# A change to a kernel

A Trainium2 kernel in Tile. Each change is traced through the code before it is run; then its result is given, and at the end why.

## The inputs

From the reference program:

~~~python
D_MODEL = 1024
BATCH = 1
SEQ = 256
DEPTH = 2
N_MIXERS = 2
N_A_LAYERS = (DEPTH + 1) // 2
N_B_LAYERS = DEPTH // 2
D_FF = ((8 * D_MODEL // 3 + 127) // 128) * 128
CHUNK = 128
A_DIM = 2 * D_MODEL
A_HEADS = 8
A_HEAD_DIM = A_DIM // A_HEADS
POOL_WINDOWS = (2, 4, 8, 16)
B_GROUPS = len(POOL_WINDOWS)
B_DIM = D_MODEL
B_GROUP_DIM = B_DIM // B_GROUPS
EPS = 1e-6
kernel_name = "hybrid_sgu_pool_macaron"
_first_inputs = setup_inputs
_narrow_inputs = setup_inputs
_drawn_inputs = setup_inputs
def setup_inputs(seed: int = 0) -> dict:
    key = jax.random.key(seed)
    ks = jax.random.split(key, 16)
    f32 = jnp.float32
    nrm = lambda k, shape, fan_in: jax.random.normal(k, shape, f32) * (fan_in ** -0.5)
    gain = lambda k, shape: 1.0 + 0.02 * jax.random.normal(k, shape, f32)
    return {
        "x": jax.random.normal(ks[0], (BATCH, SEQ, D_MODEL), f32),
        "ffn_norm": gain(ks[1], (DEPTH, 2, D_MODEL)),
        "ffn_w_in": nrm(ks[2], (DEPTH, 2, D_MODEL, 2 * D_FF), D_MODEL),
        "ffn_w_out": nrm(ks[3], (DEPTH, 2, D_FF, D_MODEL), D_FF),
        "mix_norm": gain(ks[4], (DEPTH, D_MODEL)),
        "a_w_in": nrm(ks[5], (N_A_LAYERS, D_MODEL, 2 * A_DIM), D_MODEL),
        "a_v_norm": gain(ks[6], (N_A_LAYERS, A_DIM)),
        "a_w_s": nrm(ks[7], (N_A_LAYERS, A_HEADS, CHUNK, CHUNK), CHUNK),
        "a_b_s": 1.0 + 0.02 * jax.random.normal(ks[8], (N_A_LAYERS, A_HEADS, CHUNK), f32),
        "a_w_out": nrm(ks[9], (N_A_LAYERS, A_DIM, D_MODEL), A_DIM),
        "b_w_in": nrm(ks[10], (N_B_LAYERS, D_MODEL, B_DIM), D_MODEL),
        "b_w_grp": nrm(ks[11], (N_B_LAYERS, B_GROUPS, B_GROUP_DIM, B_GROUP_DIM), B_GROUP_DIM),
        "b_scale": gain(ks[12], (N_B_LAYERS, B_DIM)),
        "b_w_out": nrm(ks[13], (N_B_LAYERS, B_DIM, D_MODEL), B_DIM),
        "final_norm": gain(ks[14], (D_MODEL,)),
    }
def setup_inputs(seed=0):
    import zlib
    import numpy as np
    out = dict(_first_inputs(seed))
    spreads = {}
    factors = {'ffn_norm': 3.848,
     'mix_norm': 3.021,
     'a_v_norm': 7.393,
     'a_b_s': 5.636,
     'b_scale': 5.43,
     'final_norm': 2.873}
    for name, (base, spread) in spreads.items():
        noise = np.random.default_rng([zlib.crc32(name.encode()), seed]).standard_normal(out[name].shape)
        drawn = base * np.exp(spread * noise) if base else spread * noise
        out[name] = __import__('jax').numpy.asarray(drawn.astype(out[name].dtype))
    for name, factor in factors.items():
        out[name] = (out[name] * factor).astype(out[name].dtype)
    return out
def setup_inputs(seed=0):
    out = dict(_narrow_inputs(seed))
    wider = {'a_v_norm': 4.45, 'a_b_s': 4.11, 'b_scale': 5.43, 'final_norm': 3.24}
    for name, times in wider.items():
        mean = out[name].mean()
        out[name] = (mean + times * (out[name] - mean)).astype(out[name].dtype)
    return out
def setup_inputs(seed=0):
    import zlib
    import numpy as np
    out = dict(_drawn_inputs(seed))
    spreads = {}
    factors = {}
    for name, (base, spread) in spreads.items():
        noise = np.random.default_rng([zlib.crc32(name.encode()), seed]).standard_normal(out[name].shape)
        drawn = base * np.exp(spread * noise) if base else spread * noise
        out[name] = __import__('jax').numpy.asarray(drawn.astype(out[name].dtype))
    for name, factor in factors.items():
        out[name] = (out[name] * factor).astype(out[name].dtype)
    return out
~~~

## The kernel

This version passes the check below. Lines that stand in the diff are not repeated here, as marked.

~~~python
import math
from contextlib import ExitStack
import numpy as np
import concourse.bass as bass
import concourse.tile as tile
from concourse import mybir
from concourse.masks import make_identity
from concourse._compat import with_exitstack
F32 = mybir.dt.float32
F32R = mybir.dt.float32r
AF = mybir.ActivationFunctionType
ALU = mybir.AluOpType
P = 128
D = 1024
S = 256
FF = 2816
DEPTH = 2
EPS = 1e-6
NT = S // P
KD = D // P
A_DIM = 2 * D
HEADS = 8
HD = A_DIM // HEADS
WINDOWS = (2, 4, 8, 16)
NG = len(WINDOWS)
GD = D // NG
NCH = FF // 256
NA = 2 * A_DIM // 512
GELU_C = math.sqrt(2.0 / math.pi)
# ... lines 30 to 42 stand in the diff
    mix_norm: bass.AP,
    a_w_in: bass.AP,
    a_v_norm: bass.AP,
    a_ws: bass.AP,
    a_bs: bass.AP,
    a_w_out: bass.AP,
    b_w_in: bass.AP,
    b_w_grp: bass.AP,
    b_scale: bass.AP,
    b_w_out: bass.AP,
    final_norm: bass.AP,
    band: bass.AP,
    inv_cnt: bass.AP,
    out: bass.AP,
):
    nc = tc.nc
    V, A, G, PE = nc.vector, nc.scalar, nc.gpsimd, nc.tensor
    const = ctx.enter_context(tc.tile_pool(name="const", bufs=1))
# ... lines 61 to 119 stand in the diff
        return o
    def scaled(a, b, name):
# ... lines 122 to 209 stand in the diff
        gs, gT, rh, r2 = {}, {}, {}, {}
        def use(c, t, ps):
# ... lines 212 to 239 stand in the diff
        G.dma_start(bs, a_bs[j])
        G.affine_select(
# ... lines 242 to 257 stand in the diff
                V.tensor_tensor(s2, ms, q, op=ALU.add)
                ms = s2
            hr2 = tiny.tile([P, 1], F32, name="hr2")
# ... lines 261 to 349 stand in the diff
                c, cs = g // 2, slice((g % 2) * 256 + m * P, (g % 2) * 256 + (m + 1) * P)
                PE.matmul(ps[:, m, :], lhsT=ph[c, 0][:, cs], rhs=bm[g][:, 0:S], start=True, stop=False)
# ... lines 352 to 365 stand in the diff
                    base = g * 512 + k * 256 + m * P
                    w_h, w_l = gh[:, base:base + P], gl[:, base:base + P]
                    mm3(ps[:, m, :], w_h, w_l, pool[g][0][:, k, :], pool[g][1][:, k, :], k == 0, k == 1)
            h, l = g_tile("gh"), g_tile("gl")
# ... lines 370 to 420 stand in the diff
    t = np.arange(S)
    for g, w in enumerate(WINDOWS):
        cnt = np.minimum(t + 1, w)
        inv[g] = (1.0 / cnt).astype(np.float32)
        s = np.arange(S)[:, None]
        full = ((s <= t[None]) & (s > t[None] - w)).astype(np.float32)
        full -= np.diag(cnt).astype(np.float32)
        m[:, g, :S] = full[:P]
        m[:, g, S:] = full[P:, P:]
    return m, inv.reshape(-1)
def _layout(inputs):
# ... lines 432 to 437 stand in the diff
    def rows(w, n):
        k = w.shape[-2] // 256
        return w.reshape(n, k, 2, P, D).transpose(0, 1, 3, 2, 4).reshape(n, k, P, 2048)
    def cols(w):
        n, c = w.shape[0], w.shape[-1] // 512
        return w.reshape(n, 2, 4, P, c, 512).transpose(0, 4, 1, 3, 2, 5).reshape(n, c, 2, P, 2048)
    o["ffn_w_out"] = rows(a["ffn_w_out"], 2 * DEPTH)
    o["mix_norm"] = a["mix_norm"]
    w = a["a_w_in"]
    o["a_w_in"] = cols(np.concatenate([w[..., A_DIM:], w[..., :A_DIM]], axis=-1))
    o["a_v_norm"] = a["a_v_norm"]
    o["a_w_s"] = a["a_w_s"].transpose(0, 3, 1, 2)
    o["a_b_s"] = a["a_b_s"].transpose(0, 2, 1)
    o["a_w_out"] = rows(a["a_w_out"], a["a_w_out"].shape[0])
    o["b_w_in"] = cols(a["b_w_in"])
    n = a["b_w_grp"].shape[0]
    o["b_w_grp"] = a["b_w_grp"].reshape(n, NG, 2, P, GD).transpose(0, 3, 1, 2, 4).reshape(n, P, 2048)
    o["b_scale"] = a["b_scale"].reshape(n, KD, P).transpose(0, 2, 1)
    o["b_w_out"] = rows(a["b_w_out"], n)
    o["final_norm"] = a["final_norm"]
    o["band"], o["inv_cnt"] = _band()
    return {k: np.ascontiguousarray(v) for k, v in o.items()}
def kernel(**inputs):
    import concourse.bacc as _bacc
    from concourse.bass_utils import run_bass_kernel_spmd as _run
    nc = _bacc.Bacc("TRN2", target_bir_lowering=False, num_devices=1)
    arrays, args = {}, []
    for name, a in _layout(inputs).items():
# ... lines 466 to 472 stand in the diff
~~~

## The check

Each version is built for the chip and then run in the instruction-level simulator with its race detector on. The run must end, and the outputs must be finite and agree with the reference within bounds. A version can fail by a data race, a semaphore race, a deadlock, NaN or inf, wrong values, a read of memory that it has not written, or a refusal by the build. The simulator fills memory that was never written with NaN and refuses most reads of bytes that still belong to an earlier tile. Tile gives a tile its slot at its first write; tiles of one tag take their slots in the order in which the code first writes them, while other ready work may be reordered; a deadlock over slots is found when the kernel is built.

## Change 1, to the kernel above

~~~diff
--- before.py
+++ after.py
@@ -30,13 +30,14 @@
 RAW_BUFS = 2
 W_BUFS = 5
 LAG = 2
-TURN = 5
-T2K = 9
+PACE = 3
+T2K = 8
 @with_exitstack
 def trunk_kernel(
     ctx: ExitStack,
     tc: tile.TileContext,
     x_in: bass.AP,
+    ffn_norm0: bass.AP,
     ffn_norm: bass.AP,
     ffn_w_in: bass.AP,
     ffn_w_out: bass.AP,
@@ -61,59 +62,122 @@
     rawp = ctx.enter_context(tc.tile_pool(name="rawp", bufs=RAW_BUFS))
     wp = ctx.enter_context(tc.tile_pool(name="wp", bufs=W_BUFS))
     hp = ctx.enter_context(tc.tile_pool(name="hp", bufs=1))
-    gp = ctx.enter_context(tc.tile_pool(name="gp", bufs=22))
+    gp = ctx.enter_context(tc.tile_pool(name="gp", bufs=24))
     tmp = ctx.enter_context(tc.tile_pool(name="tmp", bufs=2))
     tiny = ctx.enter_context(tc.tile_pool(name="tiny", bufs=4))
     pm = ctx.enter_context(tc.tile_pool(name="pm", bufs=6, space=bass.MemoryType.PSUM))
     pt = ctx.enter_context(tc.tile_pool(name="pt", bufs=2, space=bass.MemoryType.PSUM))
     x = [const.tile([P, D], F32, name=f"x{t}") for t in range(NT)]
-    for t in range(NT):
-        nc.sync.dma_start(x[t], x_in[t * P:(t + 1) * P, :])
     ident = const.tile([P, P], F32, name="ident")
-    make_identity(nc, ident)
     neg_half = const.tile([P, 1], F32, name="neg_half")
-    G.memset(neg_half, -0.5)
+    gcol = const.tile([P, KD], F32, name="gcol")
+    fl = "p k t -> p (k t)"
     def f32(ap):
         return ap.bitcast(F32)
-    def load_raw(src):
-        raw = rawp.tile([P, 2048], F32, name="raw", tag="raw")
-        nc.sync.dma_start(raw, src)
-        return raw
-    def load(src):
-        raw = load_raw(src)
-        hi = wp.tile([P, 2048], F32R, name="whi", tag="whi")
-        lo = wp.tile([P, 2048], F32R, name="wlo", tag="wlo")
-        for h in range(2):
-            c = slice(h * 1024, (h + 1) * 1024)
-            A.copy(hi[:, c], raw[:, c])
-            V.tensor_tensor(lo[:, c], raw[:, c], f32(hi[:, c]), op=ALU.subtract)
-        return hi, lo
-    def load_gain(src):
-        g = tmp.tile([P, D], F32, name="gain", tag="gain")
-        G.dma_start(g, src.partition_broadcast(P))
-        return g
+    def t2k(name):
+        return tmp.tile([P, 512], F32, name=name, tag="t2k", bufs=T2K)
+    def g_tile(name, cols=None):
+        return gp.tile(cols or [P, 2, S], F32R, name=name, tag="g2k")
     pending = []
-    in_pending = [False]
+    state = {"in": False, "cool": 0, "hush": 0, "loaded": 0, "unit": 0, "piece": 0, "taken": 0, "free": 0}
     def later(n, fn):
         pending.append([n, fn])
     def tick(flush=False):
-        if in_pending[0]:
+        if state["in"]:
             return
-        in_pending[0] = True
+        state["in"] = True
         for p in pending:
             p[0] -= 1
+        state["cool"] -= 1
+        state["hush"] -= 1
         while True:
             due = [p for p in pending if flush or p[0] <= 0]
             if not due:
                 break
             pending.remove(due[0])
             due[0][1]()
-        in_pending[0] = False
+        pump()
+        state["in"] = False
     def mm3(acc, ah, al, bh, bl, start, stop):
         PE.matmul(acc, lhsT=ah, rhs=bh, start=start, stop=False)
         PE.matmul(acc, lhsT=ah, rhs=bl, start=False, stop=False)
         PE.matmul(acc, lhsT=al, rhs=bh, start=False, stop=stop)
         tick()
+    units = []
+    for i in range(DEPTH):
+        j = i // 2
+        units += [ffn_w_in[2 * i, c, u] for c in range(NCH) for u in range(2)]
+        units += [ffn_w_out[2 * i, u] for u in range(NCH)]
+        if i % 2 == 0:
+            units += [a_w_in[j, c, u] for c in range(NA) for u in range(2)]
+            units += [a_w_out[j, u] for u in range(A_DIM // 256)]
+        else:
+            units += [b_w_in[j, 0, u] for u in range(2)] + [b_w_grp[j]]
+            units += [b_w_in[j, 1, u] for u in range(2)]
+            units += [b_w_out[j, u] for u in range(4)]
+        units += [ffn_w_in[2 * i + 1, c, u] for c in range(NCH) for u in range(2)]
+        units += [ffn_w_out[2 * i + 1, u] for u in range(NCH)]
+    raws, ws_ = {}, {}
+    def fetch(parts=1):
+        n = state["loaded"]
+        if n == len(units):
+            return
+        state["loaded"] += 1
+        raws[n] = rawp.tile([P, 2048], F32, name="raw", tag="raw")
+        w = 2048 // parts
+        for q in range(parts):
+            nc.sync.dma_start(raws[n][:, q * w:(q + 1) * w], units[n][:, q * w:(q + 1) * w])
+    def pieces(n):
+        return 4 if n < 2 else 2
+    def split_piece(now=False):
+        n, q = state["unit"], state["piece"]
+        if q == 0:
+            ws_[n] = tuple(wp.tile([P, 2048], F32R, name=f"w{e}", tag=f"w{e}") for e in ("hi", "lo"))
+        (hi, lo), raw = ws_[n], raws[n]
+        w = 2048 // pieces(n)
+        c = slice(q * w, (q + 1) * w)
+        A.copy(hi[:, c], raw[:, c])
+        last = q + 1 == pieces(n)
+        state["unit"], state["piece"] = (n + 1, 0) if last else (n, q + 1)
+        def low():
+            V.tensor_tensor(lo[:, c], raw[:, c], f32(hi[:, c]), op=ALU.subtract)
+            if last:
+                fetch()
+        lows.append(low)
+        later(2, lambda: run_lows(low))
+        if now:
+            run_lows(low)
+    lows = []
+    def run_lows(upto):
+        while upto in lows:
+            lows.pop(0)()
+    def ahead():
+        return state["unit"] < min(len(units), state["free"] + W_BUFS)
+    def pump():
+        if state["cool"] <= 0 and state["hush"] <= 0 and ahead():
+            split_piece()
+            state["cool"] = PACE
+    def take():
+        n = state["taken"]
+        state["taken"] += 1
+        while state["unit"] <= n:
+            assert state["unit"] < state["free"] + W_BUFS
+            split_piece()
+            forced.append(n)
+        if lows and state["unit"] - n < 2:
+            run_lows(lows[-1])
+        return (n,) + ws_[n]
+    done, forced = set(), []
+    def release(w):
+        def f():
+            done.add(w[0])
+            while state["free"] in done:
+                state["free"] += 1
+        later(1, f)
+    def load_gain(src):
+        g = tmp.tile([P, D], F32, name="gain", tag="gain")
+        G.dma_start(g, src.partition_broadcast(P))
+        return g
     def rsqrt(ms, tag):
         o = tiny.tile([P, 1], F32, name=tag, tag=tag, bufs=2)
         G.tensor_tensor(o, ms, neg_half, op=ALU.pow)
@@ -122,88 +186,108 @@
         o = tiny.tile([P, 1], F32, name=name)
         V.tensor_scalar(o, a, b, None, op0=ALU.mult)
         return o
-    def split(ps, hi, lo):
+    def split(ps, hi, lo, gap=1):
         A.copy(hi, ps)
-        V.tensor_tensor(lo, ps, f32(hi), op=ALU.subtract)
-    def rstd(t):
-        parts = []
-        for h in range(2):
-            c = slice(h * 512, (h + 1) * 512)
-            sq = tmp.tile([P, 512], F32, name="sq", tag="t2k", bufs=T2K)
-            a = tiny.tile([P, 1], F32, name="ssq", bufs=6)
-            A.activation(sq, x[t][:, c], AF.Square, scale=1.0 / 32.0, accum_out=a)
-            parts.append(a)
+        low = lambda: V.tensor_tensor(lo, ps, f32(hi), op=ALU.subtract)
+        if gap:
+            later(gap, low)
+        else:
+            low()
+    def square(t, c):
+        sq = t2k("sq")
+        a = tiny.tile([P, 1], F32, name="ssq", bufs=6)
+        A.activation(sq[:, :c.stop - c.start], x[t][:, c], AF.Square, scale=1.0 / 32.0, accum_out=a)
+        return a
+    def rstd(t, parts):
         ms = tiny.tile([P, 1], F32, name="ms")
         V.tensor_scalar(ms, parts[0], parts[1], EPS, op0=ALU.add, op1=ALU.add)
         return rsqrt(ms, f"rstd{t}")
     def norm_T(gain):
-        hh = [hp.tile([P, KD, P], F32R, name=f"hh{t}", tag=f"hh{t}") for t in range(NT)]
-        hl = [hp.tile([P, KD, P], F32R, name=f"hl{t}", tag=f"hl{t}") for t in range(NT)]
-        hT = [[hh[t], hl[t], None] for t in range(NT)]
+        hT = [[None, None, None] for _ in range(NT)]
+        ssq = {0: [], 1: []}
+        def tiles(t, h):
+            if h == 0:
+                for e, n in enumerate(("hh", "hl")):
+                    hT[t][e] = hp.tile([P, KD, P], F32R, name=f"{n}{t}", tag=f"{n}{t}")
+            return hT[t][:2]
+        def stat(t, h):
+            ssq[t].append(square(t, slice(h * 512, (h + 1) * 512)))
+            if h == 1:
+                later(2, lambda: hT[t].__setitem__(2, rstd(t, ssq[t])))
+        def first(t, h):
+            ps = pt.tile([P, 512], F32, name="tp", tag="tp")
+            for e in range(4):
+                k = 4 * h + e
+                PE.transpose(ps[:, e * P:(e + 1) * P], x[t][:, k * P:(k + 1) * P], ident)
+            hh, hl = tiles(t, h)
+            for e in range(4):
+                k = 4 * h + e
+                p_, g_ = ps[:, e * P:(e + 1) * P], gcol[:, k:k + 1]
+                A.activation(hh[:, k, :], p_, AF.Copy, scale=g_)
+                V.scalar_tensor_tensor(hl[:, k, :], p_, g_, f32(hh[:, k, :]), op0=ALU.mult, op1=ALU.subtract)
         def half(t, h):
             c = slice(h * 512, (h + 1) * 512)
-            xs = tmp.tile([P, 512], F32, name="xs", tag="t2k", bufs=T2K)
-            V.tensor_tensor(xs, x[t][:, c], gain[:, c], op=ALU.mult)
+            xs = t2k("xs")
+            V.tensor_tensor(xs, x[t][:, c], gain[0][:, c], op=ALU.mult)
+            state["hush"] = 4
             def turn():
                 ps = pt.tile([P, 512], F32, name="tp", tag="tp")
                 for k in range(4):
                     PE.transpose(ps[:, k * P:(k + 1) * P], xs[:, k * P:(k + 1) * P], ident)
                 ks = slice(4 * h, 4 * h + 4)
-                fl = "p k t -> p (k t)"
-                split(ps, hh[t][:, ks, :].rearrange(fl), hl[t][:, ks, :].rearrange(fl))
-                if h == 1:
-                    hT[t][2] = rstd(t)
-            later(TURN + 2 * h, turn)
-        return half, hT
-    def proj_in(units, hT, use):
-        for c in range(len(units)):
-            w = [load(u) for u in units[c]]
+                hh, hl = tiles(t, h)
+                split(ps, hh[:, ks, :].rearrange(fl), hl[:, ks, :].rearrange(fl))
+                later(2, lambda: stat(t, h))
+            later(3, turn)
+        return half, first, stat, hT
+    def proj_in(chunks, hT, use, first=False):
+        for c in range(chunks):
+            w = []
             for t in range(NT):
                 ps = pm.tile([P, 512], F32, name="mm", tag="mm")
                 for k in range(KD):
-                    wh, wl = w[k // 4]
+                    if len(w) <= k // 4:
+                        w.append(take())
+                    _, wh, wl = w[k // 4]
                     cs = slice((k % 4) * 512, (k % 4 + 1) * 512)
                     mm3(ps, hT[t][0][:, k, :], hT[t][1][:, k, :], wh[:, cs], wl[:, cs], k == 0, k == KD - 1)
+                    if t == NT - 1 and k % 4 == 3:
+                        release(w[k // 4])
                 use(c, t, ps)
-    def proj_out(units, lhs, scale, half, tail=False):
-        n = len(units)
-        acc = [[pm.tile([P, 512], F32, name="mm", tag="mm") for _ in range(2)] for _ in range(NT)]
+    def proj_out(n, lhs, scale, half, tail=False):
+        segs = [[slice(0, 512), slice(512, 1024)] for _ in range(NT)]
+        if tail:
+            segs[-1][1:] = [slice(512, 768), slice(768, 1024)]
+        acc = [[pm.tile([P, 512], F32, name="mm", tag="mm")[:, 0:c.stop - c.start] for c in s_] for s_ in segs]
         w = []
-        def part(u, t, hs=(0, 1)):
-            hi, lo = w[u]
+        def part(u, t, h):
+            while len(w) <= u:
+                w.append(take())
+            _, hi, lo = w[u]
+            c = segs[t][h]
             for j in range(2):
-                for h in hs:
-                    ah, al = lhs(2 * u + j, t)
-                    cs = slice(j * 1024 + h * 512, j * 1024 + (h + 1) * 512)
-                    mm3(acc[t][h], ah, al, hi[:, cs], lo[:, cs], u == 0 and j == 0, u == n - 1 and j == 1)
-        def finish(t, hs=(0, 1)):
-            for h in hs:
-                c = slice(h * 512, (h + 1) * 512)
+                ah, al = lhs(2 * u + j, t)
+                cs = slice(j * 1024 + c.start, j * 1024 + c.stop)
+                mm3(acc[t][h], ah, al, hi[:, cs], lo[:, cs], u == 0 and j == 0, u == n - 1 and j == 1)
+        for u in range(n - LAG):
+            for t in range(NT):
+                for h in range(len(segs[t])):
+                    part(u, t, h)
+            release(w[u])
+        for t in range(NT):
+            for h, c in enumerate(segs[t]):
+                for u in range(n - LAG, n):
+                    part(u, t, h)
+                    if t == NT - 1 and c.stop == D:
+                        release(w[u])
                 V.scalar_tensor_tensor(x[t][:, c], acc[t][h], scale(t), x[t][:, c], op0=ALU.mult, op1=ALU.add)
                 half(t, h)
-        for u in range(n - LAG):
-            w.append(load(units[u]))
-            for t in range(NT):
-                part(u, t)
-        for u in range(n - LAG, n):
-            w.append(load(units[u]))
-            part(u, 0)
-        finish(0)
-        for hs in ((0,), (1,)) if tail else ((0, 1),):
-            for u in range(n - LAG, n):
-                part(u, 1, hs)
-            finish(1, hs)
-    def norm_after(gain_src):
-        return norm_T(load_gain(gain_src))
-    def g_tile(name):
-        return gp.tile([P, 2, S], F32R, name=name, tag="g2k")
     def transpose_pair(srcs):
         ps = pt.tile([P, 2, S], F32, name="tp", tag="tp")
         for t in range(NT):
             for j in range(2):
                 PE.transpose(ps[:, j, t * P:(t + 1) * P], srcs[t][:, j * P:(j + 1) * P], ident)
         hi, lo = g_tile("gh"), g_tile("gl")
-        fl = "p k t -> p (k t)"
         split(ps.rearrange(fl), hi.rearrange(fl), lo.rearrange(fl))
         return hi, lo
     def ffn(i, hT, half, tail=False):
@@ -212,28 +296,26 @@
             if c == 0:
                 r = hT[t][2]
                 rh[t], r2[t] = scaled(r, 0.5, f"rh{t}"), scaled(r, r, f"r2{t}")
-            th = tmp.tile([P, 256], F32, name="th", tag="c1k", bufs=4)
+            th = tmp.tile([P, 256], F32, name="th", tag="c1k", bufs=2)
             A.activation(th, ps[:, 0:256], AF.Tanh, scale=rh[t])
-            s = tmp.tile([P, 256], F32, name="s", tag="c1k", bufs=4)
-            V.scalar_tensor_tensor(s, th, 1.0, ps[:, 0:256], op0=ALU.add, op1=ALU.mult)
-            g = tmp.tile([P, 256], F32, name="g", tag="g1k", bufs=4)
-            V.scalar_tensor_tensor(g, s, r2[t], ps[:, 256:512], op0=ALU.mult, op1=ALU.mult)
-            gs[c, t] = g
+            def mul():
+                s = tmp.tile([P, 256], F32, name="s", tag="c1k", bufs=2)
+                V.scalar_tensor_tensor(s, th, 1.0, ps[:, 0:256], op0=ALU.add, op1=ALU.mult)
+                g = tmp.tile([P, 256], F32, name="g", tag="g1k", bufs=4)
+                V.scalar_tensor_tensor(g, s, r2[t], ps[:, 256:512], op0=ALU.mult, op1=ALU.mult)
+                gs[c, t] = g
+            later(1, mul)
             if t == NT - 1:
-                later(TURN, lambda: turn(c))
+                later(5, lambda: turn(c))
         def turn(c):
             gT[c] = transpose_pair([gs[c, 0], gs[c, 1]])
-        proj_in([[ffn_w_in[i, c, u] for u in range(2)] for c in range(NCH)], hT, use)
+        proj_in(NCH, hT, use)
         def lhs(k, t):
             hi, lo = gT[k // 2]
             return hi[:, k % 2, t * P:(t + 1) * P], lo[:, k % 2, t * P:(t + 1) * P]
-        proj_out([ffn_w_out[i, u] for u in range(NCH)], lhs, lambda t: 0.25, half, tail)
-    def mixer_a(j, hT, half):
-        vn_g = []
-        for h in range(2):
-            t_ = tmp.tile([P, D], F32, name="gain", tag="gain")
-            G.dma_start(t_, a_v_norm[j, h * D:(h + 1) * D].partition_broadcast(P))
-            vn_g.append(t_)
+        proj_out(NCH, lhs, lambda t: 0.25, half, tail)
+    def prep_a(j):
+        vn = load_gain(a_v_norm[j, 0:D])
         wm = tmp.tile([P, HEADS, P], F32, name="wm", tag="wm", bufs=1)
         G.dma_start(wm, a_ws[j])
         bs = tiny.tile([P, HEADS], F32, name="bs", bufs=1)
@@ -242,16 +324,26 @@
             out=wm, in_=wm, compare_op=ALU.is_ge, fill=0.0, base=0,
             pattern=[[0, HEADS], [1, P]], channel_multiplier=-1,
         )
-        r, vs, ssq, yT, ws, k_sq, k_th = {}, {}, {0: [], 1: []}, {}, {}, {}, {}
-        def gelu2(ps, t, o):
-            a = tmp.tile([P, 512], F32, name="ga", tag="t2k", bufs=T2K)
+        return [vn], wm, bs
+    def mixer_a(j, hT, half, prep, next_gain):
+        vn_g, wm, bs = prep
+        vn_g.append(load_gain(a_v_norm[j, D:2 * D]))
+        r, vs, ssq, yT, ws, k_sq, k_th, rv = {}, {}, {0: [], 1: []}, {}, {}, {}, {}, {}
+        def gelu2(ps, t, o, after=None):
+            a, b, th = t2k("ga"), t2k("gb"), t2k("gt")
             A.activation(a, ps, AF.Square, scale=k_sq[t])
-            b = tmp.tile([P, 512], F32, name="gb", tag="t2k", bufs=T2K)
-            V.scalar_tensor_tensor(b, a, 1.0, ps, op0=ALU.add, op1=ALU.mult)
-            th = tmp.tile([P, 512], F32, name="gt", tag="t2k", bufs=T2K)
-            A.activation(th, b, AF.Tanh, scale=k_th[t])
-            V.scalar_tensor_tensor(o, th, 1.0, ps, op0=ALU.add, op1=ALU.mult)
-        def gate_weights(t):
+            def s1():
+                V.scalar_tensor_tensor(b, a, 1.0, ps, op0=ALU.add, op1=ALU.mult)
+                later(1, s2)
+            def s2():
+                A.activation(th, b, AF.Tanh, scale=k_th[t])
+                later(1, s3)
+            def s3():
+                V.scalar_tensor_tensor(o, th, 1.0, ps, op0=ALU.add, op1=ALU.mult)
+                if after:
+                    later(1, after)
+            later(1, s1)
+        def v_scale(t):
             ms = ssq[t][0]
             for q in ssq[t][1:]:
                 s2 = tiny.tile([P, 1], F32, name="ssum")
@@ -261,89 +353,108 @@
             V.tensor_scalar(hr2, r[t], r[t], 0.5, op0=ALU.mult, op1=ALU.mult)
             m = tiny.tile([P, 1], F32, name="msv")
             V.tensor_scalar(m, ms, hr2, EPS, op0=ALU.mult, op1=ALU.add)
-            rv = rsqrt(m, "rv")
-            o = tiny.tile([P, 1], F32, name="rvr")
-            V.tensor_scalar(o, rv, r[t], 0.5, op0=ALU.mult, op1=ALU.mult)
-            ws[t] = []
-            for q in range(2):
-                wsh = gp.tile([P, 4, P], F32R, name="wsh", tag="g2k")
-                wsl = gp.tile([P, 4, P], F32R, name="wsl", tag="g2k")
-                A.activation(wsh, wm[:, 4 * q:4 * q + 4, :], AF.Copy, scale=o)
-                V.scalar_tensor_tensor(wsl, wm[:, 4 * q:4 * q + 4, :], o, f32(wsh), op0=ALU.mult, op1=ALU.subtract)
-                ws[t] += [(wsh[:, e, :], wsl[:, e, :]) for e in range(4)]
+            q = rsqrt(m, "rv")
+            def fin():
+                rv[t] = tiny.tile([P, 1], F32, name=f"rvr{t}", bufs=1)
+                V.tensor_scalar(rv[t], q, r[t], 0.5, op0=ALU.mult, op1=ALU.mult)
+                later(0, lambda: gate_weights(t, 0))
+            later(1, fin)
+        def gate_weights(t, q):
+            wsh, wsl = g_tile("wsh", [P, 4, P]), g_tile("wsl", [P, 4, P])
+            A.activation(wsh, wm[:, 4 * q:4 * q + 4, :], AF.Copy, scale=rv[t])
+            for e in range(4):
+                ws[t, 4 * q + e] = wsh[:, e, :], wsl[:, e, :]
+            def low():
+                V.scalar_tensor_tensor(wsl, wm[:, 4 * q:4 * q + 4, :], rv[t], f32(wsh), op0=ALU.mult, op1=ALU.subtract)
+            later(1, low)
         def use(c, t, ps):
             if c == 0:
                 r[t] = hT[t][2]
                 k_sq[t] = scaled(r[t], math.sqrt(0.044715), f"ksq{t}")
                 k_th[t] = scaled(r[t], GELU_C, f"kth{t}")
             if c < 4:
-                v = tmp.tile([P, 512], F32, name="v", tag="t2k", bufs=T2K)
-                gelu2(ps, t, v)
-                sq = tmp.tile([P, 512], F32, name="sq", tag="t2k", bufs=T2K)
-                a = tiny.tile([P, 1], F32, name="ssv", bufs=8)
-                A.activation(sq, v, AF.Square, scale=1.0 / 64.0, accum_out=a)
-                ssq[t].append(a)
-                vg = tmp.tile([P, 512], F32, name="vg", tag="t2k", bufs=T2K)
-                V.tensor_tensor(vg, v, vn_g[c // 2][:, (c % 2) * 512:(c % 2 + 1) * 512], op=ALU.mult)
-                vh = gp.tile([P, 512], F32R, name="vh", tag="g2k")
-                vl = gp.tile([P, 512], F32R, name="vl", tag="g2k")
-                split(vg, vh, vl)
-                vs[c, t] = vh, vl
-                if c == 3:
-                    gate_weights(t)
+                v = t2k("v")
+                def after():
+                    sq = t2k("sq")
+                    a = tiny.tile([P, 1], F32, name="ssv", bufs=8)
+                    A.activation(sq, v, AF.Square, scale=1.0 / 64.0, accum_out=a)
+                    ssq[t].append(a)
+                    vg = t2k("vg")
+                    G.tensor_tensor(vg, v, vn_g[c // 2][:, (c % 2) * 512:(c % 2 + 1) * 512], op=ALU.mult)
+                    vh, vl = g_tile("vh", [P, 512]), g_tile("vl", [P, 512])
+                    later(2, lambda: split(vg, vh, vl))
+                    vs[c, t] = vh, vl
+                    if c == 3:
+                        later(1, lambda: v_scale(t))
+                gelu2(ps, t, v, after)
                 return
             q = c - 4
-            u = tmp.tile([P, 512], F32, name="u", tag="t2k", bufs=T2K)
+            u = us[q, t] = t2k("u")
             gelu2(ps, t, u)
+            if t == 0 and q == 1:
+                for t_ in range(NT):
+                    later(1 + t_, lambda t_=t_: gate_weights(t_, 1))
+                later(4, next_gain)
+            if t == NT - 1:
+                for t_ in range(NT):
+                    later(4 + t_, lambda t_=t_: gate(q, t_))
+                later(10, lambda: turn(2 * q))
+                later(12, lambda: turn(2 * q + 1))
+        us, ys = {}, {}
+        def gate(q, t):
             vh, vl = vs[q, t]
             pg = pt.tile([P, 512], F32, name="tp", tag="tp")
             for e in range(2):
                 cs = slice(e * HD, (e + 1) * HD)
-                mm3(pg[:, cs], *ws[t][2 * q + e], vh[:, cs], vl[:, cs], True, True)
-            for e in range(2):
-                hd = 2 * q + e
-                cs = slice(e * HD, (e + 1) * HD)
-                y = tmp.tile([P, HD], F32, name="y", tag="g1k", bufs=4)
-                V.scalar_tensor_tensor(y, pg[:, cs], bs[:, hd:hd + 1], u[:, cs], op0=ALU.add, op1=ALU.mult)
-                ys[hd, t] = y
-            if t == NT - 1:
-                later(8, lambda: turn(2 * q))
-                later(10, lambda: turn(2 * q + 1))
-        ys = {}
+                mm3(pg[:, cs], *ws[t, 2 * q + e], vh[:, cs], vl[:, cs], True, True)
+            def mul():
+                for e in range(2):
+                    hd = 2 * q + e
+                    cs = slice(e * HD, (e + 1) * HD)
+                    y = tmp.tile([P, HD], F32, name="y", tag="g1k", bufs=4)
+                    V.scalar_tensor_tensor(y, pg[:, cs], bs[:, hd:hd + 1], us[q, t][:, cs], op0=ALU.add, op1=ALU.mult)
+                    ys[hd, t] = y
+            later(2, mul)
         def turn(hd):
             yT[hd] = transpose_pair([ys[hd, 0], ys[hd, 1]])
-        proj_in([[a_w_in[j, c, u] for u in range(2)] for c in range(NA)], hT, use)
+        proj_in(NA, hT, use)
         def lhs(k, t):
             hi, lo = yT[k // 2]
             return hi[:, k % 2, t * P:(t + 1) * P], lo[:, k % 2, t * P:(t + 1) * P]
         half_r = {t: scaled(r[t], 0.5, f"hr{t}") for t in range(NT)}
-        proj_out([a_w_out[j, u] for u in range(A_DIM // 256)], lhs, lambda t: half_r[t], half)
-    def mixer_b(j, hT, half):
-        bm = []
-        for g in range(NG):
-            braw = tmp.tile([P, 384], F32, name="braw", tag="t2k", bufs=T2K)
-            nc.sync.dma_start(braw, band[:, g, :])
-            b = gp.tile([P, 384], F32R, name="bm", tag="g2k")
-            A.copy(b, braw)
-            bm.append(b)
+        proj_out(A_DIM // 256, lhs, lambda t: half_r[t], half)
+    def prep_b(j):
+        braw = tmp.tile([P, NG, 384], F32, name="braw", tag="wm", bufs=1)
+        G.dma_start(braw, band)
+        sc = tiny.tile([P, KD], F32, name="sc", bufs=1)
+        G.dma_start(sc, b_scale[j])
+        return braw, sc
+    def mixer_b(j, hT, half, prep, next_gain):
+        braw, sc = prep
         ic = tmp.tile([P, NG, S], F32, name="gain", tag="gain")
         G.dma_start(ic.rearrange("p g t -> p (g t)"), inv_cnt.partition_broadcast(P))
-        sc = tiny.tile([P, KD], F32, name="sc", bufs=1)
-        G.dma_start(sc, b_scale[j])
+        later(3, next_gain)
+        bm = []
+        def bands():
+            for g in range(NG):
+                b = g_tile("bm", [P, 384])
+                A.copy(b, braw[:, g, :])
+                bm.append(b)
+        later(10, bands)
         ph, plo = {}, {}
         def use(c, t, ps):
-            h = gp.tile([P, 512], F32R, name="ph", tag="g2k")
-            l = gp.tile([P, 512], F32R, name="pl", tag="g2k")
+            h, l = g_tile("ph", [P, 512]), g_tile("pl", [P, 512])
             r = hT[t][2]
             A.activation(h, ps, AF.Copy, scale=r)
-            V.scalar_tensor_tensor(l, ps, r, f32(h), op0=ALU.mult, op1=ALU.subtract)
             ph[c, t], plo[c, t] = h, l
+            later(1, lambda: V.scalar_tensor_tensor(l, ps, r, f32(h), op0=ALU.mult, op1=ALU.subtract))
             if t == NT - 1:
                 for e in range(2):
                     later(3 + e, lambda g=2 * c + e: pools(g))
-                    later(8 + e, lambda g=2 * c + e: group(g))
-        pool, yT = {}, {}
-        gh, gl = load(b_w_grp[j])
+                    later(8 + 2 * e, lambda g=2 * c + e: group(g))
+            if c == 0 and t == NT - 1:
+                grp.append(take())
+        pool, yT, grp = {}, {}, []
         def pools(g):
             ps = pt.tile([P, 2, S], F32, name="tp", tag="tp")
             for m in range(2):
@@ -352,14 +463,14 @@
                 PE.matmul(ps[:, m, :], lhsT=plo[c, 0][:, cs], rhs=bm[g][:, 0:S], start=False, stop=False)
                 PE.matmul(ps[:, m, P:S], lhsT=ph[c, 1][:, cs], rhs=bm[g][:, S:S + P], start=False, stop=False)
                 PE.matmul(ps[:, m, P:S], lhsT=plo[c, 1][:, cs], rhs=bm[g][:, S:S + P], start=False, stop=True)
-            pf = tmp.tile([P, 2, S], F32, name="pf", tag="t2k", bufs=T2K)
+            pf = t2k("pf").rearrange("p (k t) -> p k t", k=2)
             for m in range(2):
                 V.tensor_tensor(pf[:, m, :], ps[:, m, :], ic[:, g, :], op=ALU.mult)
             h, l = g_tile("qh"), g_tile("ql")
-            fl = "p k t -> p (k t)"
-            split(pf.rearrange(fl), h.rearrange(fl), l.rearrange(fl))
+            later(1, lambda: split(pf.rearrange(fl), h.rearrange(fl), l.rearrange(fl)))
             pool[g] = h, l
         def group(g):
+            _, gh, gl = grp[0]
             ps = pt.tile([P, 2, S], F32, name="tp", tag="tp")
             for m in range(2):
                 for k in range(2):
@@ -370,51 +481,92 @@
             for m in range(2):
                 s_ = sc[:, 2 * g + m:2 * g + m + 1]
                 A.activation(h[:, m, :], ps[:, m, :], AF.Copy, scale=s_)
-                V.scalar_tensor_tensor(l[:, m, :], ps[:, m, :], s_, f32(h[:, m, :]), op0=ALU.mult, op1=ALU.subtract)
+            def low():
+                for m in range(2):
+                    s_ = sc[:, 2 * g + m:2 * g + m + 1]
+                    V.scalar_tensor_tensor(l[:, m, :], ps[:, m, :], s_, f32(h[:, m, :]), op0=ALU.mult, op1=ALU.subtract)
+            later(1, low)
             yT[g] = h, l
+            if g == NG - 1:
+                release(grp[0])
         def lhs(k, t):
             hi, lo = yT[k // 2]
             return hi[:, k % 2, t * P:(t + 1) * P], lo[:, k % 2, t * P:(t + 1) * P]
-        proj_in([[b_w_in[j, c, u] for u in range(2)] for c in range(2)], hT, use)
-        proj_out([b_w_out[j, u] for u in range(4)], lhs, lambda t: 1.0, half)
-    def final_after(gain_src):
-        gain = load_gain(gain_src)
-        xg = {}
+        proj_in(2, hT, use)
+        proj_out(4, lhs, lambda t: 1.0, half)
+    def final_norm_of(gain):
+        xg, ssq = {}, {0: [], 1: []}
         def half(t, h):
-            c = slice(h * 512, (h + 1) * 512)
-            xg[t, h] = tmp.tile([P, 512], F32, name="xs", tag="t2k", bufs=T2K)
-            V.tensor_tensor(xg[t, h], x[t][:, c], gain[:, c], op=ALU.mult)
-            if h == 0:
+            last = t == NT - 1
+            n = len(ssq[t])
+            c = [slice(0, 512), slice(512, 768) if last else slice(512, 1024), slice(768, 1024)][n]
+            ssq[t].append(square(t, c))
+            done = n == (2 if last else 1)
+            xg[t, n] = t2k("xs")
+            if not done:
+                V.tensor_tensor(xg[t, n][:, :c.stop - c.start], x[t][:, c], gain[0][:, c], op=ALU.mult)
+                if n == 1:
+                    e = tiny.tile([P, 1], F32, name="sse")
+                    V.tensor_tensor(e, ssq[t][0], ssq[t][1], op=ALU.add)
+                    ssq[t][0] = e
                 return
-            r = rstd(t)
-            for h in range(2):
-                c = slice(h * 512, (h + 1) * 512)
-                o = tmp.tile([P, 512], F32, name="o", tag="t2k", bufs=T2K)
-                if h == 0:
-                    A.activation(o, xg[t, h], AF.Copy, scale=r)
-                else:
-                    V.tensor_scalar(o, xg[t, h], r, None, op0=ALU.mult)
-                nc.sync.dma_start(out[t * P:(t + 1) * P, c], o)
+            r = rstd(t, [ssq[t][0], ssq[t][n]])
+            o = [t2k("o") for _ in range(n + 1)]
+            q = [slice(0, 512), slice(512, 768) if last else slice(512, 1024), slice(768, 1024)]
+            A.activation(o[0], xg[t, 0], AF.Copy, scale=r)
+            nc.scalar.dma_start(out[t * P:(t + 1) * P, q[0]], o[0])
+            if last:
+                V.tensor_scalar(o[1][:, 0:256], xg[t, 1][:, 0:256], r, None, op0=ALU.mult)
+                V.scalar_tensor_tensor(o[1][:, 256:512], x[t][:, c], r, gain[0][:, c], op0=ALU.mult, op1=ALU.mult)
+            else:
+                V.scalar_tensor_tensor(o[1], x[t][:, c], r, gain[0][:, c], op0=ALU.mult, op1=ALU.mult)
+            nc.sync.dma_start(out[t * P:(t + 1) * P, 512:1024], o[1])
         return half
-    with tc.manual_schedule(engines={mybir.EngineType.PE}):
-        half, hT = norm_after(ffn_norm[0, 0])
+    E = mybir.EngineType
+    with tc.manual_schedule(engines={E.PE, E.Activation, E.DVE, E.Pool, E.SP}):
+        for h in range(2):
+            nc.sync.dma_start(x[0][:, h * 512:(h + 1) * 512], x_in[0:P, h * 512:(h + 1) * 512])
+        nc.scalar.dma_start(gcol, ffn_norm0)
+        fetch(4)
+        fetch(4)
+        nc.sync.dma_start(x[1], x_in[P:2 * P, :])
+        make_identity(nc, ident)
+        G.memset(neg_half, -0.5)
+        _, first, stat, hT = norm_T(None)
+        first(0, 0)
+        split_piece(True)
+        first(0, 1)
+        for _ in range(7):
+            split_piece(True)
+        for h in range(2):
+            later(6 + h, lambda h=h: first(1, h))
         for t in range(NT):
-            for h in range(2):
-                half(t, h)
-        tick(flush=True)
+            later(3 + 6 * t, lambda t=t: [stat(t, h) for h in range(2)])
+        def gain_of(src):
+            g = []
+            return g, lambda: g.append(load_gain(src))
+        prep = []
         for i in range(DEPTH):
-            half, nxt = norm_after(mix_norm[i])
+            g, get = gain_of(mix_norm[i])
+            half, _, _, nxt = norm_T(g)
+            later(30, get)
+            later(60, lambda: prep.append((prep_a if i % 2 == 0 else prep_b)(i // 2)))
             ffn(2 * i, hT, half)
             hT = nxt
-            half, nxt = norm_after(ffn_norm[i, 1])
-            (mixer_a if i % 2 == 0 else mixer_b)(i // 2, hT, half)
+            g, get = gain_of(ffn_norm[i, 1])
+            half, _, _, nxt = norm_T(g)
+            (mixer_a if i % 2 == 0 else mixer_b)(i // 2, hT, half, prep[i], get)
             hT = nxt
+            g, get = gain_of(ffn_norm[i + 1, 0] if i + 1 < DEPTH else final_norm)
+            later(30, get)
             if i + 1 < DEPTH:
-                half, nxt = norm_after(ffn_norm[i + 1, 0])
+                half, _, _, nxt = norm_T(g)
             else:
-                half, nxt = final_after(final_norm), None
+                half, nxt = final_norm_of(g), None
             ffn(2 * i + 1, hT, half, tail=i + 1 == DEPTH)
             hT = nxt
+        tick(flush=True)
+    print("forced", forced)
 def _band():
     m = np.zeros((P, NG, 384), np.float32)
     inv = np.zeros((NG, S), np.float32)
@@ -432,6 +584,7 @@
     a = {k: np.asarray(v) for k, v in inputs.items()}
     o = {}
     o["x"] = a["x"].reshape(S, D)
+    o["ffn_norm0"] = a["ffn_norm"][0, 0].reshape(KD, P).T
     o["ffn_norm"] = a["ffn_norm"]
     w = a["ffn_w_in"].reshape(2 * DEPTH, 2, 4, P, 2, NCH, 256)
     o["ffn_w_in"] = w.transpose(0, 5, 1, 3, 2, 4, 6).reshape(2 * DEPTH, NCH, 2, P, 2048)
@@ -466,7 +619,7 @@
         arrays[f"in_{name}"] = a
         args.append(nc.dram_tensor(f"in_{name}", a.shape, mybir.dt.from_np(a.dtype), kind="ExternalInput").ap())
     args.append(nc.dram_tensor("out_0", (S, D), F32, kind="ExternalOutput").ap())
-    with tile.TileContext(nc, schedule_with_timeline_sim=True) as tc:
+    with tile.TileContext(nc) as tc:
         trunk_kernel(tc, *args)
     r = _run(nc, [arrays], core_ids=[0])
     return r.results[0]["out_0"].reshape(1, S, D)
~~~

### Trace

1. Hunks in order.
- Constants: `PACE = 3`, `T2K` 9 to 8, new input `ffn_norm0`.
- Pools: `gp` 22 to 24 slots; new `gcol`; weights move to `fetch`, `split_piece`, `take`, `release` on tags raw (2), whi and wlo (5).
- `split` defers its low half one tick. `square`, `stat`, `rstd` are deferred. New `first` on tag tp.
- `proj_in` and `proj_out` use `take`; the tail has five mm accumulators.
- `ffn`: c1k 4 to 2, `mul` deferred.
- `mixer_a`: gelu staged, `gate`, `turn` and `gate_weights` deferred, `vg` on GpSimd.
- `mixer_b`: `braw` on tag wm, `bands` deferred.
- Final norm in three segments.
- `manual_schedule` now covers PE, Activation, DVE, Pool, SP.
- Layout gains `ffn_norm0`; the timeline option is dropped.

2. Tick rule. One `mm3` outside a callback is one tick. A `later(n)` set inside a callback is first decremented at the next tick. `mm3` inside `gate` or `group` does not tick. A ffn chunk is 16 ticks, with `use(c,0)` after tick 8 and `use(c,1)` after tick 16.

3. Prologue. Does a split meet an unfetched raw? Both `fetch(4)` load units 0 and 1. Eight `split_piece(True)` calls cover them, and the last low of each fetches units 2 and 3. The pending `run_lows(low)` finds `low` gone and does nothing. `stat(0)` runs at tick 3 and `rstd` at 5, before `use(0,0)` at 8. `first(1,h)` runs at 6 and 7, before tick 9. `stat(1)` at 9 gives `rstd` at 11, before 16. `first` reads only PSUM on ScalarE and VectorE with an SBUF pointer scalar, which is legal; `gcol` is written by its DMA earlier.

4. Weight lows. Can a matmul be traced before its `lo` is written? If `state["unit"] - n < 2`, `take` flushes all lows. Otherwise unit n+1 has all its pieces issued. Through `pump` these are 3 ticks apart while a low fires after 2, so unit n is complete. Raw n+2 is fetched at the last low of n, and two pieces of n+1 lie between, 6 ticks when pumped. A forced `take` leaves a difference of 1 and flushes.

5. Does the `assert` in `take` fire? Supply is one unit per 6 ticks. `proj_in` consumes one per 8. `proj_out` consumes one per 8 without the tail, and the last two are released at the end. At most two units of the earlier phase and two new ones are held, plus `grp` in `mixer_b`. There chunk 1 holds units n+2, n+3, n+4. `group(3)` fires 10 ticks into `proj_out` and frees at 11; `w[0]` is n+5 at tick 0 and `w[1]` is n+6 at tick 8. `free` stands at n+2, so n+6 < n+7 holds. `w[2]` comes at 16, after the release.

6. c1k with two slots. `th(c,0)` takes slot A, `s` takes B one tick later and reads `th`, and `g` reads `s`. The next `th` comes eight ticks on, after both readers. `turn(c)` at +5 follows `mul` at +1. `gT[10]` is set at tick 5 of `proj_out` and first used at u=10.

7. Norm boundary. In the LAG part each (t,h) costs 4 ticks, so `half` runs at T+4, 8, 12, 16. Turns fire at T+7, 11, 15, 19, and lows one tick later. The next `proj_in` starts at T+17 with t=0, whose halves were done at T+12. t=1 begins at T+25; its low ran at T+20. `stat(1,1)` at T+21 gives `rstd` at T+23, before `use(0,1)` at T+32. `stat(0,1)` at T+13 gives `rstd` at T+15. Old `hh` readers ended before `proj_out`.

8. `mixer_a` name timing. For `use` at tick U: s1 U+1, s2 U+2, s3 U+3, `after` U+4, split U+6, low U+7. For (3,1), U=64: `v_scale` 69, `fin` 70 with `gate_weights(1,0)` in the same loop, `wsl` at 71. `use(4,1)` is at 80, so `gate(0,0)` is 84 and `gate(0,1)` 85, `mul` at 86 and 87, turns at 90 and 92. `u(4,1)` is written at 83. `gate_weights(t,1)` runs at 89 and 90; heads 4 to 7 are first needed at q=2, tick 116. For q=3 the turns fall at ticks 10 and 12 of `proj_out`; `yT[6]` is needed at tick 48.

9. t2k ring of 8. Each u-use creates u, ga, gb, gt, first written in the order ga, gb, gt, u. So `u(q,0)` is position 4 (tick 75), `u(q,1)` position 8 (83). The next use at 88 writes ga at 88, gb 89, gt 90, u 91. Even if ga took the slot of `u(q,0)`, its reader `mul` ran at 86, and the reader of `u(q,1)` at 87. All readers come first in program order. For v-uses: ga, gb, gt, v, sq, vg, six per 8 ticks. `vg` is last read at U+7, before the next use at U+8. No wait points forward.

10. g2k ring of 24. `ffn` holds 22 `gT` tiles. In `mixer_a`, the old `gT` readers end before the first `vh`. Live count: 16 v tiles, 4 ws at ticks 61 and 70, total 20. `gate(0,·)` ends four v tiles at 85. At 89 and 90 four more ws arrive, bringing allocations to 24. At 90 to 93 the four `yT` tiles are allocations 25 to 28; the oldest four are `vh, vl` of (0,0) and (0,1), last read at 84 and 85. In a strict ring, for q=1 allocations 29 to 32 at 106 meet v(1,·), read at 100 and 101, and q=2 meets v(2,·). For q=3 a strict ring gives: 13,14 v(3,0), then 15,16 ws(0,0) written at 62, then v(3,1). All were last read by tick 133, before the turns at 138. The ring closes exactly at 24.

11. `mixer_b`. `bands` at tick 10 precedes `pools(0)` at 19. `grp` is appended at 16, `group(0)` at 24. `pools(0)` splits at 20, low at 21. For c=1, `group(2)` at tick 8 and `group(3)` at 10 of `proj_out`; `yT[1]` came at 26, `yT[2]` is needed after tick 16 in the LAG part. Allocations: ph 2, bm 4, ph 2, pools 4, groups 4, then 4+4+4, total 28; numbers 25 to 28 meet `ph(0,0)` and `bm[0]`, `bm[1]`, last read at 20. `braw` follows `wm`, whose readers ended long before.

12. Gain tag, two slots, Pool now in order. Sequence: mix gain, vn0, vn1, next gain. vn1 is issued after the last `half` reading the mix gain. The next gain at 92 follows vn0's readers at 36. In layer 1: mix gain, `ic`, next gain at tick 3, which takes the mix slot, already read. Final gain takes `ic`'s slot later.

13. mm slots. Five accumulators at the tail against six slots: the last `ps` readers fire at tick 1, the fifth accumulator starts at tick 8. In `mixer_a`, s3 fires at tick 3 and the slot it holds is not needed by four accumulators. `acc` slices of 256 columns own a bank each.

14. Final norm. For t=1, `xg[1,2]` and `o[2]` are created and never written or read; for t=0, `xg[0,1]` likewise. They take no slot; how the builder treats an untouched tile the Trainium skill does not say. Columns: `o[1]` holds 512:768 and 768:1024, `e` sums segments 0 and 1, and segment 2 is added in `rstd`. `sq[:, :256]` is only written.

15. Space. gp grows 4 KiB, t2k drops 2, c1k drops 2, wm grows 4 to 6 KiB: about 2 KiB more. Sum per partition: const 8.5, raw 16, wp 80, hp 16, gp 48, t2k 16, gain 8, c1k 2, g1k 4, wm 6 = 204.5 KiB = 209,408 bytes. `tiny`, `gcol`, `neg_half` add roughly 80 slots of 32 bytes, about 2,600, giving about 212,000 against about 212,992 usable. It fits narrowly.

16. Weighing. No deferred read precedes its write and no slot wait points forward. The riskiest access is the `yT` write in `turn` reusing a v slot, closed by `later(4 + t_, ...gate...)` preceding `later(10, ...)` with `bufs=24`. A refusal for space or untouched tiles is the remaining possibility. The forecast is a pass.

Verdict before the run: it passes the check (chance of passing: 62 in 100).

### Result

The version passed the check.

## Why change 1 passed

A near version read memory that it had not written, or went out of bounds:

~~~text
RuntimeError: Attempt to read data for sbuf tensor wlo_6024 (id: 987) accessed memory that's potentially conflicting with
  - wlo_5695 (line 135, id: 943)
~~~

From that version to this one (the hunks that bear on the fault; 2 others are left out):

~~~diff
--- before.py
+++ after.py
@@ -144,8 +144,12 @@
             if last:
                 fetch()
+        lows.append(low)
+        later(2, lambda: run_lows(low))
         if now:
-            low()
-        else:
-            later(2, low)
+            run_lows(low)
+    lows = []
+    def run_lows(upto):
+        while upto in lows:
+            lows.pop(0)()
     def ahead():
         return state["unit"] < min(len(units), state["free"] + W_BUFS)
@@ -160,6 +164,9 @@
             assert state["unit"] < state["free"] + W_BUFS
             split_piece()
+            forced.append(n)
+        if lows and state["unit"] - n < 2:
+            run_lows(lows[-1])
         return (n,) + ws_[n]
-    done = set()
+    done, forced = set(), []
     def release(w):
         def f():
~~~

The weakest place is the deferred low half of each weight unit. `split_piece` issues `A.copy(hi[:, c], raw[:, c])` at once and holds `low` back two ticks. Without a drain, when `take` must force the split (`while state["unit"] <= n`), or `pump` has only just issued the last piece, it returns with a `low` still unissued, and the `mm3` calls that follow read `lo`. Dependencies follow the order in which the code is traced, so a matmul traced ahead of `low` does not wait for it.

The passing code queues each `low` in `lows`, and `take` drains the queue: `if lows and state["unit"] - n < 2: run_lows(lows[-1])`. At a difference of 2 or more, apart from unit 0, whose lows ran at once in `split_piece(True)`, both pieces of unit n+1 were issued after unit n's last piece, through `pump` at least 3 ticks apart, so the 2-tick delay has already fired.

For a split without `now`, the near version had only `later(2, low)` and no drain. Its message names a read of `wlo_6024` over bytes still held by `wlo_5695`: a reused wlo slot read before the new tile's write of those bytes, which the simulator refuses. That rule stands in the check. The reader is a matmul in `mm3`, since nothing else reads a `lo` tile; the message names neither it nor the unit. On a chip it would read an older unit's low weights (not run).

The trace in hindsight. The forecast was right. Step 4 decided it: it named the flush in `take`. Step 16 ranked the g2k ring as riskiest instead.

False steps:
- 10, "13,14 v(3,0), then 15,16 ws(0,0) written at 62": in order of first write they are `vh` and `wsh` at 62, then `vl` and `wsl` at 63, together still 13 to 16. "4 ws at ticks 61 and 70" should read 62 and 70.
- 10, "the four `yT` tiles are allocations 25 to 28": `turn(0)` at 90 writes its `hi` before `gate_weights(1,1)` runs, so the `yT` tiles are 22, 25, 27 and 28, and `wsl` of (1,1) is 26. The four oldest v tiles that 25 to 28 meet were still last read at 84 and 85, so the conclusion stands.
- 3, "`first` reads only PSUM": its `V.scalar_tensor_tensor` also reads `f32(hh[:, k, :])` from SBUF. With one PSUM tensor input it is legal all the same.

Step 15's 80 tiny slots was a guess; step 14 left untouched tiles open. The pass settles both for the build.

To carry over. When a producer instruction is deferred through a callback queue and a consumer can force production on demand, check that the forced path issues every pending write of that tile before returning it to the reader.
